# A change to a kernel

A Trainium2 kernel in Tile. Each change is traced through the code before it is run; then its result is given, and at the end why.

## The inputs

From the reference program:

~~~python
D_MODEL = 1024
BATCH = 1
SEQ = 1024
DEPTH = 2
CTX_LEN = 256
GRID_W = 64
N_MIXERS = 3
EPS = 1e-6
D_FF = 4 * D_MODEL
ATTN_HEADS = 8
ATTN_HD = D_MODEL // ATTN_HEADS // 2
ATTN_VD = 2 * ATTN_HD
QK_COLS = ATTN_HEADS * 2 * ATTN_HD
V_COLS = ATTN_HEADS * ATTN_VD
Q_BLOCK = 128
ROPE_BASE = 10000.0
S5_GROUP = 16
S5_GROUPS = D_MODEL // S5_GROUP
S5_STATE = 64
S5_CHUNK = 128
LRU_BW = 256
LRU_WIDTH = ((4 * D_MODEL // 3 + LRU_BW - 1) // LRU_BW) * LRU_BW
LRU_BLOCKS = LRU_WIDTH // LRU_BW
LRU_C = 8.0
CONV_W = 4
CONV_LEFT = 2
kernel_name = "hybrid_diffattn_s5_rglru_ctxprefix"
~~~

The reference program's inputs, by name, type and shape:

~~~text
x: float32 [1, 1024, 1024]
c: float32 [1, 1024]
ctx: float32 [1, 256, 1024]
c_ctx: float32 [1024]
ada_w: float32 [2, 1024, 6144]
ada_b: float32 [2, 6144]
norm_g: float32 [2, 4, 1024]
mlp_w1: float32 [2, 1024, 4096]
mlp_w2: float32 [2, 4096, 1024]
attn_w_qkv: float32 [1, 1024, 3072]
attn_w_o: float32 [1, 1024, 1024]
attn_lambda: float32 [1, 4, 64]
attn_subln: float32 [1, 128]
s5_a_re: float32 [1, 2, 64, 64]
s5_a_im: float32 [1, 2, 64, 64]
s5_b_re: float32 [1, 2, 64, 64, 16]
s5_b_im: float32 [1, 2, 64, 64, 16]
s5_c_re: float32 [1, 2, 64, 16, 64]
s5_c_im: float32 [1, 2, 64, 16, 64]
s5_log_dt: float32 [1, 2, 64]
s5_d: float32 [1, 1024]
s5_w_glu: float32 [1, 1024, 2048]
lru_w_in: float32 [0, 1024, 3072]
lru_conv_w: float32 [0, 4, 1536]
lru_conv_b: float32 [0, 1536]
lru_w_gate: float32 [0, 2, 2, 6, 256, 256]
lru_b_gate: float32 [0, 2, 2, 1536]
lru_a_param: float32 [0, 2, 1536]
lru_w_out: float32 [0, 1536, 1024]
~~~

## The kernel

This version passes the check below. Parts that the changes do not touch are left out, as marked.

~~~python
import numpy as np
import concourse.bass as bass
import concourse.tile as tile
from concourse import mybir
F32 = mybir.dt.float32
F32R = mybir.dt.float32r
I32 = mybir.dt.int32
AF = mybir.ActivationFunctionType
ALU = mybir.AluOpType
AX = mybir.AxisListType
KB = 256
EPS = 1e-6
# ... lines 13 to 46 left out
class Ring:
    def __init__(self, items):
        self.items, self.i = list(items), -1
    def next(self):
        self.i += 1
        return self.items[self.i % len(self.items)]
class Prog:
    def __init__(self, tc, I, out, dbg=None, stop=None):
        self.tc, self.nc, self.I, self.out = tc, tc.nc, I, out
# ... lines 56 to 58 left out
    def dma(self, out, in_):
        return self.nc.sync.dma_start(out=out, in_=in_)
# ... lines 61 to 66 left out
    def rv(self, off, *dims):
        return self.view(self.R, off, dims)
# ... lines 69 to 72 left out
    def bank(self, i, n=512):
        return self.PS[:, i * 512 : i * 512 + n]
# ... lines 75 to 81 left out
    def drain(self):
        while self.bg:
            self.step()
    def stages(self, fns, gap=None):
        at = max([self.epi_at] + [at + len(f) for at, f in self.epi]) if gap is None else self.epi_at
# ... lines 87 to 97 left out
    def mm3(self, out, ah, al, bh, bl, first, last, **kw):
        mm = self.nc.tensor.matmul
        mm(out, ah, bh, start=first, stop=False, **kw)
        mm(out, ah, bl, start=False, stop=False, **kw)
        mm(out, al, bh, start=False, stop=last, **kw)
# ... lines 103 to 115 left out
    def setup(self):
        nc, I = self.nc, self.I
# ... lines 118 to 124 left out
        rows, rows2, rows3 = self.fv(0, 128), self.fv(0.5, 128)[0:96], self.fv(1, 128)[0:64]
# ... lines 126 to 134 left out
        self.dma(rows[0:8, :], I["c"].rearrange("o (k p) -> (o k) p", p=128))
        self.dma(rows[8:16, :], I["c_ctx"].rearrange("(k p) -> k p", p=128))
        b = self.misc.next()
        nc.tensor.transpose(b[:, 0:16], rows[0:16, :], self.ident[0:16, 0:16])
# ... lines 139 to 188 left out
    def ada_half_load(self, ws, l, seg, half):
        c0 = 1024 * seg + 512 * half
        for kk, w in enumerate(ws):
            self.dma(w, self.I["ada_w"][l].rearrange("(k p) n -> p k n", p=128)[:, 2 * kk : 2 * kk + 2, c0 : c0 + 512])
# ... lines 193 to 218 left out
    def row_bc(self, dst, l, seg, m):
        self.dma(dst, self.rowd[l, seg, m].partition_broadcast(128))
# ... lines 221 to 237 left out
    G_TOK = (512, 512, 256)
# ... lines 239 to 243 left out
    def to_feature(self, tiles, A, B, hi, lo, banks, tmps, k, eng=None, act=False):
        nc = self.nc
        b = banks.next()
        n = 128 * len(tiles)
        for i, t in enumerate(tiles):
# ... lines 249 to 257 left out
    def v_norm(self, g):
        tiles = []
# ... lines 260 to 262 left out
        for x in xs:
            for sl in range(2):
                r = self.rms(x[:, sl], self.f0(4.5, 1024))
                self.nc.gpsimd.tensor_scalar(x[:, sl], x[:, sl], r, 1.0, ALU.mult, ALU.mult)
                tiles.append(x[:, sl])
        return tiles
    def phase_v(self):
        nc, I = self.nc, self.I
# ... lines 271 to 274 left out
        banks = [Ring([self.bank(i) for i in b]) for b in ((4, 6), (4, 6, 7), (4, 6, 7))]
        proj = Ring([self.bank(i) for i in range(4)])
        wr = [(self.rv(51 - 8 * i, 2, 512), self.rv(55 - 8 * i, 2, 512)) for i in range(4)]
        wt = [(hi[:, j], lo[:, j]) for hi, lo in wr for j in range(2)]
        wq = I["attn_w_qkv"][0].rearrange("(k p) n -> p k n", p=128)
        stg = Ring([self.rv(x, 2, 512) for x in (19, 23)])
# ... lines 281 to 289 left out
        def feature(g, k, eng=None):
            m = 1 if g == 2 else 0
            self.to_feature(tiles[g], A[:, m], B[:, m], self.hT[g][0], self.hT[g][1], banks[g], tmps[g], k, eng, k % 2 == 1)
        def product(b, g, i, k, ks=range(8)):
            hh, hl = (t[:, k, 128 * i : 128 * i + 128] for t in self.hT[g])
            self.mm3(b, hh, hl, wt[k][0], wt[k][1], k == ks[0], k == ks[-1])
        def out(b, nb, g, i):
            kt = (2 + 4 * g + i) if g < 2 else i
            s = stg.next()
            nc.scalar.activation(s[:, 0], b, AF.Copy)
            nc.vector.tensor_tensor(s[:, 1], b, s[:, 0].bitcast(F32), ALU.subtract)
            for h in range(2):
                self.dma(self.Vd[4 * nb : 4 * nb + 4, h, :, kt].rearrange("h p e -> p h e"),
                         s[:, h].bitcast(F32).rearrange("p (h e) -> p h e", h=4))
        tiles = [self.v_norm(0)]
        acc = self.bank(5)
        for half in range(2):
            for seg in (1, 0):
                self.ada_half(0, seg, half, self.bank(5 if seg else 7))
            kk = range(2 * half, 2 * half + 2)
            weights(load(self.raw, 0, kk), kk, [nc.vector if half else nc.gpsimd] * 2)
        self.raw = Ring([self.wv(4 * i, 1024) for i in range(3)])
        self.bg = [self.interleave([self.ada(0, seg, acc) for seg in (2, 3, 4)] + [self.rows_out(0, acc)],
                                   [self.s5_prep()])]
        bs = [proj.next() for _ in range(4)]
        for k in range(8):
            feature(0, k, nc.vector)
            for i in range(4):
                product(bs[i], 0, i, k)
        tiles.append(self.v_norm(1))
        for i in range(4):
            out(bs[i], 0, 0, i)
        for k in range(8):
            feature(1, k)
            self.step()
        tiles.append(self.v_norm(2))
        raws = load(Ring([self.f0(32.5, 1024), self.f0(36.5, 1024)]), 1, (3, 2))
        tok = [(g, i) for g in range(3) for i in range(len(self.G_TILES[g]))]
        for nb in range(2):
            for n, (g, i) in enumerate(tok[4 * (1 - nb) :]):
                if nb == 0 and n < 2:
                    for k in range(4 * n, 4 * n + 4):
                        feature(2, k)
                b = proj.next()
                ks = range(7, -1, -1) if (nb, n) in ((0, 5), (1, 0)) else range(8)
                for k in ks:
                    product(b, g, i, k, ks)
                if nb == 0 and n == 1:
                    raws += load(Ring([self.fv(0, 1024), self.fv(4, 1024)]), 1, (1, 0))
                elif nb == 0 and n == 5:
                    weights(raws, range(3, -1, -1), [None] * 4)
                out(b, nb, g, i)
                if nb and n == 1:
                    queries = self.b_start()
                if nb and n:
                    next(queries, None)
                self.step(6 if nb and n else 7)
        self.drain()
        for _ in queries:
            pass
    def proj_weights(self, h, T):
        wq = self.I["attn_w_qkv"][0].rearrange("(k p) n -> p k n", p=128)
        raw = shaped(self.raw.next(), (8, 128))
        self.dma(raw, wq[:, :, 1024 * T + 128 * h : 1024 * T + 128 * h + 128])
        wt = []
        def split(half):
            hi, lo = self.wr.next()
            self.split(hi, lo, raw[:, 4 * half : 4 * half + 4], self.nc.gpsimd)
            wt.extend((hi[:, j], lo[:, j]) for j in range(4))
            return wt
        return split
    def proj_group(self, h, T, g, wt):
        nc = self.nc
        n, c0 = self.G_TOK[g], (256, 768, 0)[g]
        b = self.qb.next()[:, 0:n]
        scale = 1.0 if T else -0.125
        t = slice(c0 - 256, c0 + 256)
        hT = self.hT[g]
        q, sw, qc, s = self.rq, self.rs, self.rc, self.stg[:, :, 0:n]
        def product(k):
# ... lines 370 to 378 stand in the diff
            out()
        def evac():
            nc.scalar.activation(q, b, AF.Copy, scale=scale)
            nc.vector.scalar_tensor_tensor(qc, b, scale, self.cosT[:, t], ALU.mult, ALU.mult)
            for j in range(4):
                self.dma(sw[32 * j : 32 * j + 32], q[32 * (j ^ 1) : 32 * (j ^ 1) + 32])
        def sine():
            nc.gpsimd.tensor_tensor(sw, sw, self.sinT[:, t], ALU.mult)
        def add():
            nc.vector.tensor_tensor(qc, qc, sw, ALU.add)
        def store():
            self.split(s[:, 0], s[:, 1], qc)
            out()
        return [product(k) for k in range(8)], [direct] if g == 2 else [evac, None, sine, add, store]
    def lam_setup(self):
        nc, I = self.nc, self.I
        t, pr = self.fv(0, 256), self.fv(1, 2, 64)
        self.dma(t, I["attn_lambda"].rearrange("o a b -> o (a b)").to_broadcast((128, 256)))
        t4 = shaped(t, (2, 2, 64))
        nc.vector.tensor_tensor(pr, t4[:, :, 0], t4[:, :, 1], ALU.mult)
        st = self.lamc = self.cst.tile([128, 12], F32, name="lamc")
        nc.vector.tensor_reduce(st[:, 0:2], pr, AX.X, ALU.add)
        nc.scalar.activation(st[:, 2:4], st[:, 0:2], AF.Exp)
        nc.scalar.activation(st[:, 4:6], st[:, 2:4], AF.Ln)
        nc.vector.tensor_tensor(st[:, 4:6], st[:, 0:2], st[:, 4:6], ALU.subtract)
        nc.vector.tensor_scalar(st[:, 4:6], st[:, 4:6], 1.0, None, ALU.add)
        nc.vector.tensor_tensor(st[:, 2:4], st[:, 2:4], st[:, 4:6], ALU.mult)
        nc.vector.tensor_tensor(st[:, 6:7], st[:, 3:4], st[:, 2:3], ALU.subtract)
        nc.vector.tensor_scalar(st[:, 6:7], st[:, 6:7], -0.2, None, ALU.add)
        self.neglam = st[:, 6:7]
        self.dma(st[:, 7:8], I["attn_subln"].rearrange("o e -> e o"))
        nc.vector.tensor_scalar(st[:, 7:8], st[:, 7:8], 0.8, None, ALU.mult)
# ... lines 411 to 436 stand in the diff
            for c in range(2):
                ts(p[c], self.PS[:, 1280 * c : 1280 * c + 1280], 1.0, None, ALU.mult, ALU.min, accum_out=sm[:, c : c + 1])
    def exps(self, u, c, p, sm, s0, sn):
        nc = self.nc
        if u == 0:
            for t in range(2):
                x = p[c][:, 256 * t : 256 * t + 256]
                nc.scalar.activation(x, x, AF.Exp, bias=sm[:, 2 * t + c : 2 * t + c + 1], scale=-1.0,
                                     accum_out=(sn if c else s0)[:, t : t + 1])
        else:
            nc.scalar.activation(p[c], p[c], AF.Exp, bias=sm[:, c : c + 1], scale=-1.0,
                                 accum_out=sn[:, 0:1] if c else s0[:, u + 1 : u + 2])
    def combine(self, u, p, s0, sn):
        v = self.nc.vector
        for t in range(2 if u == 0 else 1):
            q = t if u == 0 else u + 1
            v.reciprocal(sn[:, 2:3], sn[:, t : t + 1])
            v.scalar_tensor_tensor(sn[:, 3:4], s0[:, q : q + 1], sn[:, 2:3], self.neglam, ALU.mult, ALU.mult)
            k = slice(256 * t, 256 * t + 256) if u == 0 else slice(0, 1280)
            v.scalar_tensor_tensor(p[0][:, k], p[1][:, k], sn[:, 3:4], p[0][:, k], ALU.mult, ALU.add)
    def w_part(self, u, w, n, tb):
        if u == 0:
            for kt in range(2):
                for t in range(2):
                    self.nc.tensor.transpose(tb[:, 256 * kt + 128 * t : 256 * kt + 128 * t + 128],
                                             w[:, 256 * t + 128 * kt : 256 * t + 128 * kt + 128], self.ident)
            return shaped(tb, (2, 256)), self.wT[0][:, 0:2], self.wT[1][:, 0:2]
        k0, k1 = ((0, 4), (4, 6), (6, 10))[n]
        for kt in range(k0, k1):
            self.nc.tensor.transpose(tb[:, 128 * (kt - k0) : 128 * (kt - k0) + 128],
                                     w[:, 128 * kt : 128 * kt + 128], self.ident)
        qs = slice(128 * ((u - 1) % 2), 128 * ((u - 1) % 2) + 128)
        return shaped(tb[:, 0 : 128 * (k1 - k0)], (k1 - k0, 128)), self.wT[0][:, k0:k1, qs], self.wT[1][:, k0:k1, qs]
    def w_evac(self, tb, hi, lo, direct):
        nc = self.nc
        if direct:
            nc.scalar.activation(hi, tb, AF.Copy)
            nc.vector.tensor_tensor(lo, tb, hi.bitcast(F32), ALU.subtract)
        else:
            m, n = tb.shape[1:]
            t = shaped(self.wraw.next()[:, 0 : m * n], (m, n))
            nc.scalar.activation(t, tb, AF.Copy)
            nc.gpsimd.tensor_scalar(hi, t, 1.0, 0.0, ALU.mult, ALU.add)
            nc.gpsimd.tensor_tensor(lo, t, hi.bitcast(F32), ALU.subtract)
    def manual(self):
        nc = self.nc
        return self.tc.manual_schedule(engines={nc.tensor.engine, nc.vector.engine, nc.scalar.engine, nc.gpsimd.engine})
    AHEAD = {0: ((1, 2), (1, 0)), 2: ((1, 1),), 3: ((0, 2),), 5: ((0, 0),), 7: ((0, 1),)}
    def b_start(self):
        self.rq, self.rs, self.rc = self.fv(0, 512), self.fv(2, 512), self.fv(4, 512)
        self.cosT, self.sinT = self.wv(8, 1024), self.wv(12, 1024)
        self.raw = Ring([self.wv(0, 1024), self.wv(4, 1024)])
        self.wr = Ring([(self.rv(4 * i, 4, 128), self.rv(4 * i + 2, 4, 128)) for i in range(3)])
        self.stg = self.rv(12, 2, 512)
        self.qb = Ring([self.bank(i) for i in (4, 5)])
        splits = [self.proj_weights(0, 1), self.proj_weights(0, 0)]
        self.dma(self.cosT, self.I["cos_t"])
        self.dma(self.sinT, self.I["sin_t"])
        post = []
        for split, T in zip(splits, (1, 0)):
            split(0)
            wt = split(1)
            for g in (2, 0, 1):
                products, rest = self.proj_group(0, T, g, wt)
                for f in products:
                    f()
                for f in post:
                    f()
                rest[0]()
                post = rest[2:]
                yield
        for f in post:
            f()
    def phase_b(self):
        nc, mm = self.nc, self.nc.tensor.matmul
        p0 = Ring([self.view(self.F1, 5 * i, (1280,)) for i in range(2)])
        p1 = self.view(self.F1, 10, (1280,))
        self.wraw = Ring([self.view(self.F1, 15 + 2 * i, (512,)) for i in range(3)])
        o = self.fv(6, 256)
        sq = self.adat
# ... lines 517 to 523 stand in the diff
        def load_k(h, c):
            K = loaded[h, "k", c] = self.rv(0, 1280) if (h, c) == (7, 1) else Kr.next()
            for k0, k1 in ((0, 256), (256, 1280)):
                self.dma(K[:, k0:k1].bitcast(F32), self.Kd[h % 2, c, :, k0:k1])
        def load_v(h):
            V = loaded[h, "v"] = Vr.next(), Vr.next()
            for j in range(2):
                self.dma(V[j].bitcast(F32), self.Vd[h, j])
# ... lines 532 to 541 stand in the diff
            last = 2 if pair == 0 else 10
            for kt in range(last):
                self.mm3(pb[:, 0:256], V[0][:, kt], V[1][:, kt], self.wT[0][:, kt], self.wT[1][:, kt],
                         kt == 0, kt == last - 1)
        hst = self.fv(7, 3, 8, 10)
        def pair_out(h, pair):
            d = o7[pair % 2] if h == 7 else o
            nc.scalar.activation(d, pb[:, 0:256], AF.Copy)
            nc.gpsimd.tensor_tensor(sq, d, d, ALU.mult)
            if h < 7:
                self.dma(self.od[h, :, 256 * pair : 256 * pair + 256], d)
        def pair_sums(h, pair):
            for i in range(2):
                mm(pb[:, 256 + i : 257 + i], sq[:, 128 * i : 128 * i + 128], self.ones, start=True, stop=True)
            nc.scalar.activation(hst[:, 1, h, 2 * pair : 2 * pair + 2], pb[:, 256:258], AF.Copy)
        def norm_calc(h, q0=0, q1=10):
            tmp, v, rs = (hst[:, j, h, q0:q1] for j in range(3))
            nc.vector.tensor_tensor(tmp, tmp, tmp, ALU.mult)
            nc.vector.tensor_scalar(tmp, tmp, EPS, None, ALU.mult)
            nc.vector.scalar_tensor_tensor(v, v, 1.0 / 128, tmp, ALU.mult, ALU.add)
            return lambda: self.rsqrt(rs, v)
        nob, nrb = self.wv(4, 256), self.wv(5, 256)
        nhi, nlo = self.wv(6, 256).bitcast(F32R), self.wv(7, 256).bitcast(F32R)
        def norm_rows(h):
            nc.tensor.transpose(pb[0:10, 384:512], hst[:, 2, h], self.ident)
            rT = nrb[0:10, 0:128]
            nc.scalar.activation(rT, pb[0:10, 384:512], AF.Copy)
            self.dma(self.rsd[h], rT)
        def norm_load(h, pair):
            self.dma(nob, self.od[h, :, 256 * pair : 256 * pair + 256])
            self.dma(nrb, self.rsd[h, 2 * pair : 2 * pair + 2].rearrange("a b -> (a b)").partition_broadcast(128))
        def norm_pair(h, pair):
            nc.vector.scalar_tensor_tensor(nob, nob, self.sg, nrb, ALU.mult, ALU.mult)
            self.split(nhi, nlo, nob, nc.gpsimd)
            for j, t in enumerate((nhi, nlo)):
                self.dma(self.on[h, j, :, 256 * pair : 256 * pair + 256], t.bitcast(F32))
        cols7 = ((2, 0), (0, 0), (0, 256), (1, 0), (1, 256))
        buf6 = [(nob, nrb), (self.wv(6, 256), self.wv(7, 256))]
        pairs6 = {6: (0, 1), 7: (2, 3), 8: (4,)}
        def load6(u):
            for (ob, rb), pair in zip(buf6, pairs6[u]):
                self.dma(ob, self.od[6, :, 256 * pair : 256 * pair + 256])
                self.dma(rb, self.rsd[6, 2 * pair : 2 * pair + 2].rearrange("a b -> (a b)").partition_broadcast(128))
        def norm6(u):
            for (ob, rb), pair in zip(buf6, pairs6[u]):
                g, c0 = cols7[pair]
                nc.vector.scalar_tensor_tensor(ob, ob, self.sg, rb, ALU.mult, ALU.mult)
                self.split(self.oT[g][0][:, 6, c0 : c0 + 256], self.oT[g][1][:, 6, c0 : c0 + 256], ob, nc.gpsimd)
        o7 = [self.fv(1 + i, 256) for i in range(2)]
        diag, ones = self.fv(3, 2, 128), self.fv(0, 128)
        def norm7(pair):
            b = pb[:, 256:512]
            newton = norm_calc(7, 2 * pair, 2 * pair + 2)
            g, c0 = cols7[pair]
            def diagonals():
                newton()
                for i in range(2):
                    nc.gpsimd.tensor_scalar(diag[:, i], self.ident, hst[:, 2, 7, 2 * pair + i : 2 * pair + i + 1], 1.0,
                                            ALU.mult, ALU.mult)
            def norm():
                mm(b, ones, diag.rearrange("p a b -> p (a b)"), start=True, stop=True)
                t = o7[pair % 2]
                nc.vector.scalar_tensor_tensor(t, t, self.sg, b, ALU.mult, ALU.mult)
                self.split(self.oT[g][0][:, 7, c0 : c0 + 256], self.oT[g][1][:, 7, c0 : c0 + 256], t, nc.gpsimd)
            return diagonals, norm
        wsums, wt6 = Ring([self.wv(0, 512), self.wv(2, 512)]), []
        wregs = [(self.view(t, x, (2, 512)), self.view(t, x + 4, (2, 512))) for t, x in ((self.R1, 0), (self.R, 8), (self.R, 36))]
        wraw6 = [shaped(self.wv(x, 1024), (2, 512)) for x in (0, 8, 12)]
        def wload6(j):
            wo = self.I["attn_w_o"][0].rearrange("(k p) n -> p k n", p=128)
            self.dma(wraw6[j], wo[:, 2 * j : 2 * j + 2, 0:512])
        def wsplit6(j):
            hi, lo = wregs[j]
            self.split(hi, lo, wraw6[j], nc.gpsimd)
            wt6.extend((hi[:, i], lo[:, i]) for i in range(2))
        def beside7(u):
            if u == 0:
                self.oT = self.hgroups()
                nc.vector.memset(ones, 1.0)
            if u < 2:
# ... lines 622 to 630 stand in the diff
            b = self.bank(i - 6 if 6 < i < 8 else 7)
            def product(k):
                hh, hl = (t[:, k, c0 : c0 + 128] for t in self.oT[g])
                return lambda: self.mm3(b, hh, hl, wt6[k][0], wt6[k][1], k == 0, k == 5)
            def out():
                wsum = wsums.next()
                nc.scalar.activation(wsum, b, AF.Copy)
                self.dma(self.wod[i], wsum)
            return [product(k) for k in range(6)], [out]
        wo_order = [8, 9] + list(range(8))
        self.qb = Ring([self.bank(7)])
        load_k(0, 0)
        load_k(0, 1)
        load_q(0, 0)
        load_q(0, 1)
        load_v(0)
        units = [(h, u) for h in range(8) for u in range(9)]
        prev, todo, sums, post, tail, run7 = None, [], [], [], [], []
        split = self.proj_weights(1, 1)
        split(0)
        wts = {1: split(1)}
        def next_post():
            f = post.pop(0) if post else None
            if f:
                f()
        ready = []
        def evac():
            while ready:
                self.w_evac(*ready.pop(0))
        with self.manual():
            for n in range(72 + 5):
                h, u = units[n] if n < 72 else (8, 9)
                front = n < 72
                groups = []
                pv = todo.pop(0)[1:] if todo and todo[0][0] == n else None
                late = pv and pv[1]
                parts = 3 if prev and prev[1] else 1 if prev else 0
                if front and n - 6 >= 9 and (n - 6) % 9 < 5 and (n - 6) // 9 < 7:
                    norm_load((n - 6) // 9 - 1, (n - 6) % 9)
                if h == 7 and u > 5:
                    load6(u)
                if front:
                    K = loaded[h, 'k', 0], loaded[h, 'k', 1]
                    pair = (u + 1) // 2
                    Q = loaded[h, pair]
                    s0 = hst[:, 0, h]
                    p, sn, sm = (p0.next(), p1), self.stat.next(), self.stat.next()
                    if u == 5 and h < 7:
                        load_v(h + 1)
                        load_k(h + 1, 0)
                    if u % 2 == 0 and u < 8 and (h, pair + 1) not in loaded:
                        load_q(h, pair + 1)
                    if h < 7:
                        groups = [self.proj_group(h + 1, *a, wts[a[0]]) for a in self.AHEAD.get(u, ())]
                    if len(groups) == 2:
                        for f in groups[0][0] + groups[0][1]:
                            f()
                    self.scores(u, Q, K)
                    if u == 8 and h < 7:
                        load_k(h + 1, 1)
                        load_q(h + 1, 0)
                        load_q(h + 1, 1)
                    self.maxima(u, p, sm)
                if front:
                    if h < 7:
                        if u == 0:
                            qsplit = self.proj_weights(h + 1, 0)
                        if u == 5 and h < 6:
                            ksplit = self.proj_weights(h + 2, 1)
                if 65 <= n < 75:
                    groups = [wo_group(wo_order[n - 65])]
                fills = [[], [], []]
                if h >= 7 and groups:
                    fills = [groups[0][0][i : i + 2] for i in (0, 2, 4)]
                elif groups:
                    fills = [groups[-1][0][i:j] for i, j in (((0, 4), (4, 8), (8, 8)) if u == 3 else ((0, 3), (3, 6), (6, 8)))]
                if pv:
                    values(*pv)
                for part in range(3):
                    if part < parts:
                        tb = pb[:, 256:512] if part == 1 else self.bank(7 if part == 2 and not groups else 5)
# ... lines 712 to 798 left out
    def s5_prep(self):
        nc, I = self.nc, self.I
# ... lines 801 to 867 left out
        def to_cols(rows, T, c0, n):
            for i in range(0, n, 4):
                b = self.misc.next()
                m = min(4, n - i)
                for j in range(m):
                    nc.tensor.transpose(b[:, 128 * j : 128 * j + 128],
                                        rows[:, i + j].rearrange("p a b -> p (a b)"), self.ident)
                nc.scalar.activation(T[:, :, c0 + i : c0 + i + m], b[:, 0 : 128 * m].rearrange("p (c x) -> p x c", c=m),
# ... lines 876 to 878 left out
        def rotate():
            for c in (slice(0, 8), slice(8, 16)):
# ... lines 881 to 920 left out
        for m in (1, 2, 4):
            src = slice(1, 1 + m)
            dst = slice(1 + m, 1 + 2 * m)
# ... lines 924 to 927 left out
            tt(pr[:, dst], ta, tb, ALU.subtract)
            tt(ta, pr[:, src], fi, ALU.mult)
            tt(tb, pi[:, src], fr, ALU.mult)
            tt(pi[:, dst], ta, tb, ALU.add)
            yield
        for j, p in enumerate((pr, pi)):
# ... lines 934 to 952 left out
    def s5_tables(self, o, w, acc, acc2):
        nc, I = self.nc, self.I
        v, tt = nc.vector, nc.vector.tensor_tensor
        ins = [(y(x, 4, 34), y(x + 0.5625, 4, 32), y(x + 1.0625, 4, 32))
# ... lines 957 to 966 left out
        def load(i):
            x0 = 4 * todo[i]
            for dst, src in zip(ins[i % 3], (self.tpd, self.tcd, self.tbd)):
                self.dma(dst, src[:, x0 : x0 + 4])
        def matrices(i):
            (tp, tc_, tb_), W, XT, q = ins[i % 3], Wr[i % 2], XTr[i % 2], todo[i]
# ... lines 973 to 982 left out
        def products(i):
            tb_, W, XT, Xs, q = ins[i % 3][2], Wr[i % 2], XTr[i % 2], Xr[i % 2], todo[i]
# ... lines 985 to 995 left out
            if q % 2:
                for j in range(4):
                    dst = self.kd[x0 - 4 : x0 + 4].rearrange("(y j) c n -> j c y n", j=4)[j]
                    self.dma(dst, Ks[32 * j : 32 * j + 16])
        def lags(c):
            ys = slice(2 * c, 2 * c + 2)
# ... lines 1002 to 1056 left out
    def phase_c(self):
        nc, I = self.nc, self.I
# ... lines 1059 to 1062 left out
        wr = Ring([self.rv(4 * i, 2, 512) for i in range(12)])
        x0 = (I["x"][0], I["ctx"][0])
        A, B = self.modc[:, 0, 4], self.modc[:, 0, 3]
        yb = Ring([self.bank(i) for i in range(4)])
        tb = Ring([self.bank(5), self.bank(6)])
# ... lines 1068 to 1099 left out
        for nb in range(2):
# ... lines 1101 to 1108 left out
            for g in order:
                for i in self.G_TILES[g]:
                    y = yb.next()
                    i0 = 128 * (i - self.G_TILES[g][0])
                    hh, hl = (x[:, :, i0 : i0 + 128] for x in self.oT[g])
                    k0 = 0 if nb else 6
                    for k in range(k0, 8):
                        self.mm3(y, hh[:, k], hl[:, k], wt[k][0], wt[k][1], k == k0, k == 7)
# ... lines 1117 to 1125 left out
    PRODUCTS = (("A11", "B11", "P"), ("S1", "T1", "R"), ("S2", "T2", "P"), ("S4", "B22", "R"), ("S3", "T3", "P"),
                ("A12", "B21", "Q"), ("A22", "T4", "P"))
    def second_group(self, feature, tmps, off):
        raw = {}
        def one(k):
# ... lines 1131 to 1141 left out
        self.T = {j: (self.rv(off + 16 * j - 16, 4, 512), self.rv(off + 16 * j - 8, 4, 512)) for j in (1, 2, 3)}
        self.stages([lambda k=k, f=f: f(k) for i in range(4) for k, f in ((i, one), (i + 4, one), (i, sums))])
    def blocks(self):
        B = {}
        for g, t in enumerate(self.hT):
# ... lines 1147 to 1167 left out
    def load1(self, l, f, ring):
        w1 = self.I["mlp_w1"][l].rearrange("(k p) n -> p k n", p=128)
        raws = [ring.next() for _ in range(2)]
        for c, r in enumerate(raws):
# ... lines 1172 to 1195 left out
    def pair_products(self, w, B, mb, tmps, emit):
# ... lines 1197 to 1199 left out
        sums = {"S4": ("S2", 0, 1), "S3": ("S1", 1, 1), "A12": ("A11", 0, 0)}
        for n, x, bank in self.PRODUCTS:
            b = banks[bank]
# ... lines 1203 to 1218 left out
    def down(self, y, acc, hid, w, first, parts=1):
        nc = self.nc
        for nb in range(2):
            n = slice(512 * nb, 512 * nb + 512)
            for j, (h, lo) in enumerate(hid):
# ... lines 1224 to 1233 left out
    def mlp0_head(self):
        B = self.B = self.blocks()
        raw, ring = Ring([self.wv(8 + 2 * i, 512) for i in range(4)]), Ring([self.rv(48 + 4 * i, 2, 512) for i in range(4)])
        mb = Ring([self.bank(i) for i in (4, 7, 0, 1, 2, 3)])
        tmps = Ring([self.fv(32 + 2 * i, 512) for i in range(4)])
        for gs in ((2, 0), (1,)):
            if 1 in gs:
                self.advance()
            for f in range(self.HEAD):
                w = [self.halves(r, ring.next()) for r in self.load1(0, f, raw)]
                for g in gs:
                    n = self.G_TOK[g]
# ... lines 1246 to 1251 left out
    def mlp0_up(self):
        B, fu = self.B, lambda off, n: self.view(self.FU, off, (n,))
        raw = Ring([self.wv(2 * i, 512) for i in range(8)])
        ring = Ring([self.rv(48 + 4 * i, 2, 512) for i in range(4)] + [self.view(self.R3, 4 * i, (2, 512)) for i in range(7)])
        acc, mb = self.bank(3), Ring([self.bank(i) for i in (0, 1, 2, 4, 5, 6, 7)])
# ... lines 1257 to 1273 left out
        self.drain()
    def mlp0_start(self):
# ... lines 1276 to 1284 left out
        self.yb = Ring([self.PS[:, x : x + 1024] for x in (2048, 3072, 0)])
        self.bg = [self.s5_phases(40), self.s5_tables(40, 0, self.bank(3), self.bank(2))]
# ... lines 1287 to 1297 left out
    def load_hid(self, q, g):
        for j, (h, lo) in enumerate(self.hid_at(q, g)):
            r = self.hraw.next()[:, 0 : self.G_TOK[g]]
            self.dma(r, self.hidd[g][4 * q + j])
            self.split(h, lo, r)
    def mlp0_group(self, q, g, after):
        for n, i in enumerate(self.G_TILES[g]):
            tk = slice(128 * n, 128 * n + 128)
# ... lines 1306 to 1308 left out
    def mlp0_down(self):
# ... lines 1310 to 1314 left out
        self.drain()
# ... lines 1316 to 1332 left out
    def mlp0_rows(self, m):
        rd = lambda x: self.view(self.RD, x, (1024,)).bitcast(F32)
        rows = [self.wv(12, 1024), rd(24), rd(28)] if m else [self.wv(x, 1024) for x in (0, 4, 8)]
        for t, (l, seg) in zip(rows, ((0, 5), (1, 1), (1, 0))):
            self.row_bc(t, l, seg, m)
        self.m0rows = rows
# ... lines 1339 to 1354 left out
    def transposed(self, pr, q):
        y = self.fv(8 * pr, 2, 1024).rearrange("p s (g c) -> p g s c", c=16)[:, 16 * q : 16 * q + 16]
        c0 = 0 if pr == 4 else 32 + 32 * pr
        self.nc.vector.transpose(self.u_view()[:, 16 * q : 16 * q + 16, c0 : c0 + 32], y)
    def m0_tile(self, i):
# ... lines 1360 to 1362 left out
        y, junk = self.yacc[i], self.PS[:, 1024:2048]
# ... lines 1364 to 1366 left out
        def squares(row, eng):
            nc.scalar.activation(junk, y, AF.Square, scale=1.0 / 32, accum_out=ms)
            eng.tensor_tensor(w, y, row, ALU.mult)
# ... lines 1370 to 1384 left out
    def rms2(self, src, eps=EPS):
        nc = self.nc
        st = self.stat.next()
        for h in range(2):
            nc.scalar.activation(self.bank(3), src[:, 512 * h : 512 * h + 512], AF.Square, scale=1.0 / 32,
# ... lines 1390 to 1393 left out
    def s5(self):
        nc = self.nc
        v, act, pool, mm = nc.vector, nc.scalar, nc.gpsimd, nc.tensor.matmul
# ... lines 1397 to 1432 left out
        def xbank(n, d, j):
            b = 1024 * ((4 * n + 2 * d + j) % 3)
            return self.PS[:, b : b + 1024]
        def inputs(n, d):
            X = slots[n % 2][0] if n else shaped(x_first, (2, 4, 192))
            cols = slice(0, 160) if d == 0 else slice(32, 192)
            for j in range(2):
                b = xbank(n, d, j)
                for i in range(4):
                    o = 512 * (i // 2) + 160 * (i % 2)
                    mm(b[:, o : o + 160], X[:, d, i, 64 * j : 64 * j + 128], U[:, 4 * n + i, cols], start=True, stop=True)
        def rotate(n, d):
            (Ps, Pc), (t1, t2) = phs[(2 * n + d) % 3], ts[d][n % 2]
            for j, (t, P) in enumerate(((t1, Pc), (t2, Ps))):
# ... lines 1447 to 1457 left out
        def back(eng, n, d, j):
# ... lines 1459 to 1462 left out
            h = slice(31, 159)
            eng.tensor_tensor(o, ts[d][n % 2][1][:, :, h], (Ps if j else Pc)[:, :, h], ALU.mult)
        def outputs(n):
            X, W1, T, W2, _ = slots[n % 2]
            for i in range(4):
                o = self.bank(6 + n % 2)[:, 128 * i : 128 * i + 128]
                mm(o, U[:, 4 * n + i, 32:160], T[:, i], start=True, stop=False)
                for d in range(2):
                    for j, W in enumerate((W1, W2)):
                        mm(o, cs[d][n % 2][j][:, i], W[:, d, i], start=False, stop=d == 1 and j == 1)
# ... lines 1473 to 1479 left out
        for t, c0, w in ((A0, 0, 10), (B0, 5 * KB, 16)):
            self.dma(t, self.ptd[:, c0 : c0 + 128 * w].rearrange("p (d x w) -> p d x w", d=2, w=w)[:, :, 0:4])
# ... lines 1482 to 1485 left out
        with self.manual():
# ... lines 1487 to 1496 left out
            for n in range(19):
                run, m = n < 16, n - 2
                gelu = 0 <= m < 16
                bank, other = self.bank(6 + n % 2), self.bank(7 - n % 2)
                y = shaped(bank, (4, 8, 16))
# ... lines 1502 to 1547 left out
                for i, (a, b) in enumerate(mods):
                    if n == b:
                        self.ada_half_products(halves[i % 2 if i > 2 else 0], 1, 2 + i // 2, i % 2, self.PS[:, 1856:1984])
                if n + 1 < 16:
                    phase(n + 1, 1)
                if 3 <= n < 19:
                    tr((n - 3) // 2, 1 - n % 2, bank)
                for i, (a, b) in enumerate(mods):
# ... lines 1556 to 1561 left out
            tr_out(7, 1, bank)()
    def glu(self):
        nc, I = self.nc, self.I
        wr = Ring([self.rv(4 * i, 2, 512) for i in range(14)])
        y1 = [self.fv(4 * i, 1024) for i in range(8)]
        G = self.fv(32, 1024)
        for _ in self.rows_out(1, self.bank(3)):
# ... lines 1569 to 1572 left out
        yb = Ring([self.bank(i) for i in (0, 1, 2, 4)])
# ... lines 1574 to 1576 left out
        for g in range(2):
            for nb in range(4):
# ... lines 1579 to 1586 left out
                for t in range(4 * g, 4 * g + 4):
                    b = yb.next()
                    tk = slice(128 * (t % 4), 128 * (t % 4) + 128)
                    hh, hl = self.gT[g]
                    for k in range(8):
                        self.mm3(b, hh[:, k, tk], hl[:, k, tk], wt[k][0], wt[k][1], k == 0, k == 7)
# ... lines 1593 to 1597 left out
            if g == 0:
                self.glu_done(0, y1, G, spare, tmps, Ring([self.bank(6), self.bank(7)]))
        self.advance()
        self.glu_done(1, y1, G, [self.fv(36, 1024)] + spare[1:], tmps, Ring([self.bank(3)]))
    def glu_done(self, g, y1, G, xs, tmps, tb):
# ... lines 1603 to 1618 left out
        tiles = range(4 * g, 4 * g + 4)
        for t, x in zip(tiles, xs):
            finish(t, x)
        feature = lambda k, tmps: self.to_feature([y1[t] for t in tiles], A, B, *self.hT[g], tb, tmps, k, act=k % 2 == 1)
# ... lines 1623 to 1625 left out
        self.second_group(feature, Ring([self.fv(x, 512) for x in (40, 36, 38, 32, 34)]), 0)
    RUNS = ((0, True), (1, True), (0, False), (1, False), (0, False), (1, True), (0, False))
    def mlp1_up(self):
        nc = self.nc
        slots = [self.rv(x, 2, 512) for x in (56, 60, 64, 68, 72, 48, 52)] + [self.hv(64 + 4 * i, 2, 512) for i in range(4)]
# ... lines 1631 to 1633 left out
        mb = Ring([self.bank(i) for i in banks])
# ... lines 1635 to 1682 left out
    def mlp1_start(self):
        free = self.banks1[:4]
        self.sets = [[self.bank(i) for i in x] for x in (free, [i for i in range(8) if i not in free])]
# ... lines 1686 to 1688 left out
        self.K = None
# ... lines 1690 to 1693 left out
    def w2_block(self, dst, fp, j, h):
        f = 2 * fp + j
        self.dma(dst, self.I["mlp_w2"][1, 128 * f : 128 * f + 128, 512 * h : 512 * h + 512])
    def mlp1_load(self, s):
# ... lines 1698 to 1703 left out
        elif n == 0:
            self.w2_block(self.K[0][fp], fp, 0, 0)
            if fp > 11:
                self.w2_block(self.K[0][fp - 12], fp - 12, 0, 0)
        elif n in (2, 5):
            self.w2_block(self.K[1][fp], fp, 1, 1 if n == 2 else 0)
        self.raws[s] = a, b
    def mlp1_prep(self, s):
# ... lines 1712 to 1714 left out
        if s >= 4:
            k1, k3 = (k[fp] for k in self.K)
            if n == 1:
                tt(k1, b, k1, ALU.subtract)
            elif n in (2, 6):
                tt(k1, k3, k1, ALU.subtract)
            elif n == 4:
                tt(k3, k3, b, ALU.subtract)
            b = k3 if n in (3, 4, 5) else k1
        self.ops[s] = self.halves(a, self.slots.next()), self.halves(b, self.slots.next())
    def mlp1_down(self):
        nc = self.nc
        v, act = nc.vector, nc.scalar
        self.K = [[self.view(k, 2 * j, (512,)) for j in range(16)] for k in (self.K1, self.K3)]
        C = [self.view(self.F5, 4 * i, (1024,)) for i in range(8)]
        lo, hi = slice(0, 512), slice(512, 1024)
# ... lines 1731 to 1733 left out
        def products(s, t):
            n, fp = divmod(s, 16)
            a, w = self.ops[s]
            bank, new = self.RUNS[n]
            tk = slice(128 * t, 128 * t + 128)
            self.mm3(self.sets[bank][t], a[:, 0, tk], a[:, 1, tk], w[:, 0], w[:, 1], new and fp == 0, fp == 15,
                     skip_group_check=True)
        def evac(n, t):
            b = self.sets[self.RUNS[n][0]][t]
            dst = (C[t][:, lo], C[4 + t][:, hi], C[t][:, hi], C[t][:, hi], C[4 + t][:, hi], C[t][:, lo], None)[n]
            if n < 3:
                act.activation(dst, b, AF.Copy)
            elif n < 6:
                v.tensor_tensor(dst, dst, b, ALU.add)
# ... lines 1748 to 1768 left out
    def mlp1_done(self, t, y, b, late=None):
# ... lines 1770 to 1772 left out
        hs = slice(0, 512), slice(512, 1024)
# ... lines 1774 to 1793 left out
    def run(self):
        tc = self.tc
        pool = lambda name, **kw: tc.tile_pool(name=name, bufs=1, **kw)
        with pool("cst") as self.cst, pool("psp", space=bass.MemoryType.PSUM) as psp, \
             pool("drp", space=bass.MemoryType.DRAM) as drp, pool("hp") as hp:
            dt = lambda name, *shape: drp.tile(list(shape), F32, name=name)
            self.PS = psp.tile([128, 4096], F32, name="PS")
            self.Kd, self.Qd = dt("Kd", 2, 2, 128, 1280), dt("Qd", 2, 2, 128, 1280)
            self.Vd = dt("Vd", 8, 2, 128, 10, 128)
            self.od, self.on, self.rsd = dt("od", 7, 128, 1280), dt("on", 6, 2, 128, 1280), dt("rsd", 7, 10, 128)
# ... lines 1804 to 1808 left out
            self.hidd = [dt(f"hidd{g}", 32, 128, n) for g, n in enumerate(self.G_TOK)]
# ... lines 1810 to 1817 left out
            self.misc = Ring([self.bank(i) for i in range(6, 8)])
            with pool("r0") as rp, pool("fc") as cp:
# ... lines 1820 to 1830 left out
                for g in range(3):
                    for j in range(2):
                        self.dbg(f"oT{g}{j}", self.oT[g][j].bitcast(F32))
# ... lines 1834 to 1870 left out
            with pool("k1") as k1, pool("k3") as k3, pool("f5") as fp, pool("r5") as rp:
                self.K1, self.K3 = k1.tile([128, 32 * KB], F32, name="K1"), k3.tile([128, 32 * KB], F32, name="K3")
# ... lines 1873 to 1903 left out
~~~

## The check

Each version is built for the chip and then run in the instruction-level simulator with its race detector on. The run must end, and the outputs must be finite and agree with the reference within bounds. A version can fail by a data race, a semaphore race, a deadlock, NaN or inf, wrong values, a read of memory that it has not written, or a refusal by the build. The simulator fills memory that was never written with NaN and refuses most reads of bytes that still belong to an earlier tile. Tile gives a tile its slot at its first write; tiles of one tag take their slots in the order in which the code first writes them, while other ready work may be reordered; a deadlock over slots is found when the kernel is built.

## Change 1, to the kernel above

~~~diff
--- before.py
+++ after.py
@@ -370,9 +370,7 @@
             return lambda: self.mm3(b, wt[k][0], wt[k][1], hT[0][:, k], hT[1][:, k], k == 0, k == 7)
         def out():
             dst = self.Kd if T else self.Qd
-            for c in range(2):
-                self.dma(dst[h % 2, c, :, c0 : c0 + n].rearrange("(l r) n -> r l n", l=2),
-                         s[64 * c : 64 * c + 64].bitcast(F32))
+            self.dma(dst[h % 2, :, :, c0 : c0 + n].rearrange("l p n -> p l n"), s.bitcast(F32))
         def direct():
             nc.scalar.activation(s[:, 0], b, AF.Copy, scale=scale)
             nc.vector.scalar_tensor_tensor(s[:, 1], b, scale, s[:, 0].bitcast(F32), ALU.mult, ALU.subtract)
@@ -411,26 +409,34 @@
         self.sg = st[:, 7:8]
         self.ones = st[:, 8:9]
         nc.vector.memset(self.ones, 1.0)
+    TERMS = ((0, 0), (0, 1), (1, 0))
     def scores(self, u, Q, K):
         mm = self.nc.tensor.matmul
+        def both(qs, keys, outs):
+            made = {}
+            for n, (i, j) in enumerate(self.TERMS):
+                for c in range(2):
+                    rows = slice(64 * c, 64 * c + 64)
+                    k0, k1 = keys[c]
+                    made[c, n] = mm(self.PS[:, outs[c] : outs[c] + k1 - k0], Q[rows, i, qs], K[j][rows, k0:k1],
+                                    start=n == 0, stop=n == 2)
+            return made
         if u == 0:
             for t in range(2):
-                for c in range(2):
-                    o = self.PS[:, 512 * t + 256 * c : 512 * t + 256 * c + 256]
-                    for r in range(2):
-                        mm(o, Q[:, c, r, 128 * t : 128 * t + 128], K[c][:, 0:256], start=r == 0, stop=r == 1)
+                both(slice(128 * t, 128 * t + 128), ((0, 256), (0, 256)), (512 * t, 1024 + 512 * t))
             return
         qs = slice(128 * ((u - 1) % 2), 128 * ((u - 1) % 2) + 128)
-        for c in range(2):
-            for k0, k1 in (((0, 512), (512, 1024), (1024, 1280)), ((0, 256), (256, 768), (768, 1280)))[c]:
-                for r in range(2):
-                    mm(self.PS[:, 1280 * c + k0 : 1280 * c + k1], Q[:, c, r, qs], K[c][:, k0:k1], start=r == 0, stop=r == 1)
+        made = [both(qs, keys, (keys[0][0], 1280 + keys[1][0]))
+                for keys in (((1024, 1280), (256, 768)), ((0, 512), (768, 1280)), ((512, 1024), (0, 256)))]
+        self.tc.add_manual_dep(made[2][1, 0].ins, made[0][0, 2].ins.name,
+                               mybir.DependencyInfo(mybir.DependencyClass.Sync, mybir.DependencyReason.DATA),
+                               reason="one bank, two row tiles")
     def maxima(self, u, p, sm):
         ts = self.nc.vector.tensor_scalar
         if u == 0:
             for t in range(2):
                 for c in range(2):
-                    i = 512 * t + 256 * c
+                    i = 512 * t + 1024 * c
                     ts(p[c][:, 256 * t : 256 * t + 256], self.PS[:, i : i + 256], 1.0, None, ALU.mult, ALU.min,
                        accum_out=sm[:, 2 * t + c : 2 * t + c + 1])
         else:
@@ -517,7 +523,7 @@
         self.raw = Ring([self.wv(0, 1024)])
         Kr = Ring([self.view(self.R1, 5 * i, (1280,)) for i in range(3)])
         Vr = Ring([self.rv(36 + 5 * i, 10, 128) for i in range(3)] + [self.view(self.R1, 15, (10, 128))])
-        Qr = Ring([self.rv(51 + 4 * i, 2, 2, 256) for i in range(2)])
+        Qr = Ring([self.rv(51 + 2 * i, 2, 256) for i in range(2)])
         self.wT = self.rv(16, 10, 256), self.rv(26, 10, 256)
         pb = self.bank(6)
         loaded = {}
@@ -532,10 +538,7 @@
         def load_q(h, pair):
             Q = Qr.next()
             cols = slice(256 * pair, 256 * pair + 256)
-            self.dma(Q[:, :, 0].bitcast(F32), self.Qd[h % 2, :, :, cols].rearrange("c r n -> r c n"))
-            for hl in range(2):
-                self.dma(Q[64 * hl : 64 * hl + 64, :, 1].bitcast(F32),
-                         self.Qd[h % 2, :, 64 - 64 * hl : 128 - 64 * hl, cols].rearrange("c r n -> r c n"))
+            self.dma(Q.bitcast(F32), self.Qd[h % 2, :, :, cols].rearrange("l p n -> p l n"))
             loaded[h, pair] = Q
         def values(h, pair):
             V = loaded[h, "v"]
@@ -622,9 +625,9 @@
                 wsplit6(u + 1)
             for g, k0, k1 in {0: ((2, 0, 6),), 1: ((0, 0, 3),), 2: ((0, 3, 6),), 3: ((1, 0, 3),), 4: ((1, 3, 6),)}.get(u, ()):
                 c0 = (256, 768, 0)[g]
-                for k in range(k0, k1):
-                    for j in range(2):
-                        self.dma(self.oT[g][j][:, k].bitcast(F32), self.on[k, j, :, c0 : c0 + self.G_TOK[g]])
+                for j in range(2):
+                    self.dma(self.oT[g][j][:, k0:k1].bitcast(F32),
+                             self.on[k0:k1, j, :, c0 : c0 + self.G_TOK[g]].rearrange("k p n -> p k n"))
         def wo_group(i):
             g = 2 if i > 7 else i // 4
             c0 = 128 * (i - self.G_TILES[g][0])
~~~

### Trace

1. The hunks, in order.
- `out()` in `proj_group`: one DMA replaces two; `Kd`/`Qd` index 1 changes meaning from component `c` to hi/lo `l`.
- `scores`: new `TERMS` and `both`; three matmuls per output with 64-row contraction, row tile 0 for `c=0`, row tile 64 for `c=1`; PSUM banks 0 to 4; one manual Sync edge.
- `maxima`: for `u == 0` reads at `512*t + 1024*c`.
- `Qr`: shape (2, 256) at `rv` offsets 51 and 53.
- `load_q`: one DMA.
- `beside7`: the `on` loads are merged over `k0:k1`.

2. New DRAM layout. `s` is `stg[:, :, 0:n]`, shape [128, 2, n], with `s[:, 0]` hi and `s[:, 1]` lo. The destination `dst[h % 2, :, :, c0:c0+n]` is [2, 128, n], rearranged "l p n -> p l n" to [128, 2, n]. Shapes agree. Groups write columns 256..768, 768..1280 and 0..256, all 1280. So `Kd[h%2, 0]` is hi, `Kd[h%2, 1]` is lo, and partitions 0-63 and 64-127 are the two components. `load_k(h, c)` is unchanged and now yields `K[0]` hi and `K[1]` lo. `load_q` gives `Q[p, l, 256]`. Every byte read is written by `out()`.

3. Arithmetic. `TERMS` gives Qhi·Khi, Qhi·Klo, Qlo·Khi over `rows` of component `c`. The old code had four terms, lo·lo included; the dropped one is second order, as `mm3` defines the product by these three terms. `Q[rows, i, qs]` is [64, 128], `K[j][rows, k0:k1]` is [64, at most 512], both starting at partition `64*c`; the output has 128 partitions. Values are consistent.

4. Legality. The Trainium skill, "TensorE: Matmul & The Clock Gate", states that the row tile follows the start partition of `lhsT`/`rhs`, at 0/32/64/96. Starts 0 and 64 fit, and both operands start together. Each output is at most 512 fp32. Whether float32r operands are restricted under row tiling, the Trainium skill does not say; this stays open.

5. `u == 0`. Outputs: t=0: c0 at 0..256 (bank 0), c1 at 1024..1280 (bank 2); t=1: c0 at 512..768 (bank 1), c1 at 1536..1792 (bank 3). `maxima` reads `512*t + 1024*c` = 0, 1024, 512, 1536, matching. No bank is written by both row tiles within this unit, and no two open groups share a bank.

6. `u > 0`, by hand.
- `made[0]`: c0 keys 1024..1280 to PS 1024..1280 (bank 2); c1 keys 256..768 to PS 1536..2048 (bank 3).
- `made[1]`: c0 to 0..512 (bank 0); c1 keys 768..1280 to 2048..2560 (bank 4).
- `made[2]`: c0 keys 512..1024 to 512..1024 (bank 1); c1 keys 0..256 to 1280..1536 (bank 2).
No output crosses a bank, and PS 0..2560 is fully covered at `1280*c + key`, which `maxima` reads. Bank 2 is written by row tile 0 (`made[0]`) and row tile 64 (`made[2]`).

7. Is bank 2 ordered? The Trainium skill, "PSUM — Partial Sum Buffer", states that different row tiles may not write one bank at once and that software must synchronise them. The edge makes `made[2][1, 0]`, the first row-64 write to bank 2, wait with `DependencyClass.Sync` on `made[0][0, 2]`, the last row-0 write there. Which argument is the waiter? The first is passed as an instruction and the second as a name; read as "first depends on the named one", the edge points back in program order and cannot deadlock. Read the other way, an earlier PE instruction would wait on a later one inside `manual()`, a cycle. The printed lines do not define the direction; the choice of first-later and last-earlier fits the first reading. Matmuls complete in program order, so `made[0][0, 0]` and `[0, 1]` are covered too.

8. Written-bits in bank 2. `made[2][1, 0]` has `start=True` and clears the bits of the whole bank. The `made[0]` group has stopped by then; its data stays readable. The interleaved groups of each `both` sit in different banks (2/3, 0/4, 1/2), so no open group loses its bits.

9. Across units. Unit n+1 writes PS 1024..1280 from row tile 0, while unit n last wrote 1280..1536 from row tile 64. `maxima` of unit n reads 0..1280 (c=0), then 1280..2560 (c=1) on VectorE. The new write overlaps the c=0 read and shares bank 2 with the c=1 read; Tile serialises two engines on one bank, so it waits for the c=1 read, which itself waited for the row-64 writes. For `u = 0` to `u = 1`: row-64 wrote 1024..1280, VectorE read it, and the row-0 write follows that read. For `u = 8` to `u = 0`: the row-64 write at 1024..1280 follows the c=0 read of the row-0 data. The chain is closed through VectorE in all three cases.

10. Other PE neighbours. Full-height matmuls and transposes use banks 5, 6, 7 in `phase_b`; `scores` stays in banks 0 to 4. `wo_group` takes banks 7 and `i - 6 = 1` for i=7, which is `wo_order[9]`, n=74, after the last `scores` at n=71. `b_start` uses banks 4 and 5 before VectorE and ScalarE evacuate them, and the first bank-4 score write waits on those reads.

11. K ring lifetime. `Kr` has three slots: h0 takes slots 0, 1; `load_k(1, 0)` at u=5 takes slot 2; `load_k(1, 1)` at u=8, traced after `self.scores`, takes slot 0, whose hi data was last read by that `scores`. `load_k(2, 0)` at h=1, u=5 takes slot 1, last used by head 0. Both K tiles are read in each unit, as before, and the overwrite is a tracked write-after-read. `Kd[(h+1)%2]` is produced at u=0 and u=2, ahead of the u=5 load of hi; the exact point of the deferred `store` lies in lines 712 to 798, left out. Each old group also wrote both indices, so the dependency of each load is the same set of three stores.

12. Q ring. Slots occupy 51..53 and 53..55, inside the former 51..59. At u=8 (pair 4, slot 0 for h=0: loads 0,1,2,3,4 alternate), `load_q(h+1, 0)` takes slot 1 and `load_q(h+1, 1)` slot 0, both after `scores`. The order of loads is untouched.

13. Merged `on` loads. `on[k0:k1, j, :, c0:c0+G]` rearranges to [128, k, G]; `oT[g][j][:, k0:k1]` has that shape. Indices stay below 6, the partition dim leads on the SBUF side, and the bytes are those loaded before.

14. Weighing. Layout, values, bank bounds and written-bits close. The riskiest new access is the row-64 write to PS 1280..1536 in bank 2 beside the row-0 write to 1024..1280, closed by the `add_manual_dep` Sync edge. Residual risks are the edge direction and a build rule on 64-row float32r matmuls. The version should pass.

Verdict before the run: it passes the check (chance of passing: 70 in 100).

### Result

The version failed with a data race.

~~~text
PsumBankConflict: PSUM bank conflict (core 0): PE WRITE(PS_66) and the earlier PE WRITE(PS_66) both use PSUM bank 2, partitions 0-31, and nothing orders them: the earlier instruction is PE instruction #1091 and engine PE is only synchronized with PE instructions through #1062. PSUM collision: two Tensor Engine matmuls from different row tiles (stationary operands at SBUF partitions 0 and 64, tiling mode 64x128) write the same PSUM bank quadrant (partitions 0-127 and 0-127) without ordering. The PE array runs different row tiles of one tiling mode concurrently; on trn2 this is NRT error 1004 (PSUM_COLLISION) at 4 or more fp32 columns per matmul and silently wrong sums at 1-2 columns.
Prior Instruction I-1918 :  PE Matmult out=[dt.float32@PS_66_set+1024:[[4096, 128], [1, 256]]] in=[dt.float32r@R1_1811_set+1024:[[5120, 64], [1, 256]], dt.float32r@R0_105_set+13824:[[15104, 64], [1, 128]]] start_tensor_calc=False stop_tensor_calc=True tile_size=(64, 128) tile_position=(0, 0) 
Current Instruction I-1927 :  PE Matmult out=[dt.float32@PS_66_set+1280:[[4096, 128], [1, 256]]] in=[dt.float32r@R1_1811_set+327680:[[5120, 64], [1, 256]], dt.float32r@R0_105_set+980224:[[15104, 64], [1, 128]]] start_tensor_calc=True stop_tensor_calc=False tile_size=(64, 128) tile_position=(64, 0) 
~~~

## Trying a fix

The message pairs two PE writes in PSUM bank 2. I-1918, PE instruction #1091, has `tile_position=(0, 0)`, PS 1024..1280 and stop True: `made[0][0, 2]`. I-1927, at (64, 0) and PS 1280..1536 with start True, is `made[2][1, 0]`. Q at 13824 is 54 * 256, the lo half of slot 1, so this is the first `u == 1`. PE is synchronised only through #1062, likely the last score of `u == 0`, seen through VectorE. Thus `add_manual_dep`, naming exactly this pair, produced no effective wait; Tile leaves TensorE pairs on one bank to queue order. Five banks cannot separate two spans of 1280 columns, and banks 5 to 7 are in use. The repair must supply a real wait: a VectorE read of the first write, in the shared bank, traced before the second.

~~~diff
--- before.py
+++ after.py
@@ -411,15 +411,13 @@
         nc.vector.memset(self.ones, 1.0)
     TERMS = ((0, 0), (0, 1), (1, 0))
-    def scores(self, u, Q, K):
+    def scores(self, u, Q, K, sm):
         mm = self.nc.tensor.matmul
         def both(qs, keys, outs):
-            made = {}
             for n, (i, j) in enumerate(self.TERMS):
                 for c in range(2):
                     rows = slice(64 * c, 64 * c + 64)
                     k0, k1 = keys[c]
-                    made[c, n] = mm(self.PS[:, outs[c] : outs[c] + k1 - k0], Q[rows, i, qs], K[j][rows, k0:k1],
-                                    start=n == 0, stop=n == 2)
-            return made
+                    mm(self.PS[:, outs[c] : outs[c] + k1 - k0], Q[rows, i, qs], K[j][rows, k0:k1],
+                       start=n == 0, stop=n == 2)
         if u == 0:
             for t in range(2):
@@ -427,9 +425,8 @@
             return
         qs = slice(128 * ((u - 1) % 2), 128 * ((u - 1) % 2) + 128)
-        made = [both(qs, keys, (keys[0][0], 1280 + keys[1][0]))
-                for keys in (((1024, 1280), (256, 768)), ((0, 512), (768, 1280)), ((512, 1024), (0, 256)))]
-        self.tc.add_manual_dep(made[2][1, 0].ins, made[0][0, 2].ins.name,
-                               mybir.DependencyInfo(mybir.DependencyClass.Sync, mybir.DependencyReason.DATA),
-                               reason="one bank, two row tiles")
+        for n, keys in enumerate((((1024, 1280), (256, 768)), ((0, 512), (768, 1280)), ((512, 1024), (0, 256)))):
+            if n == 2:
+                self.nc.vector.tensor_scalar(sm[:, 2:3], self.PS[:, 1279:1280], 1.0, None, ALU.mult)
+            both(qs, keys, (keys[0][0], 1280 + keys[1][0]))
     def maxima(self, u, p, sm):
         ts = self.nc.vector.tensor_scalar
@@ -689,5 +686,5 @@
                         for f in groups[0][0] + groups[0][1]:
                             f()
-                    self.scores(u, Q, K)
+                    self.scores(u, Q, K, sm)
                     if u == 8 and h < 7:
                         load_k(h + 1, 1)
~~~

The VectorE read of PS column 1279 waits for `made[0][0, 2]`; the first row-64 write to bank 2 must then wait for that read, since Tile serialises two engines on one bank. PE is thereby synchronised past #1091. For `u > 0` the printed code leaves `sm[:, 2:3]` unused, and `u == 0` shows that the column exists. The risks are a wait not taken for disjoint columns of one bank and a later fault so far hidden; both look smaller than the fault cured. Chance of passing: 77 in 100.

The patched version passed the check.

The run confirms that one VectorE read of the shared bank, traced before the third `both`, removes the race; nothing was run on a chip. The patch cures the fault: bank 2's row-64 writes now wait for that read, which itself waits for the row-0 write. "this is the first `u == 1`" does not follow from 13824 alone: `u == 5` of head 0 reads slot 1 at the same offset.

## Why change 1 failed

The rule comes from the message and from the Trainium skill, "PSUM — Partial Sum Buffer", which agree: different row tiles of one tiling mode must not write one bank quadrant at once, and software must order them. Before the change, `scores` contracted over all 128 rows, so it had one row tile and queue order was enough. Why `add_manual_dep` had no effect is not shown; likely an edge between two TensorE instructions yields queue order only.

On a chip (not run) an overlap would raise `PSUM_COLLISION`; whether these two overlap, with eight matmuls between them, is not settled.

The trace in hindsight. Step 7 found the right bank and the right pair, then closed it wrongly: "The edge makes `made[2][1, 0]` ... wait with `DependencyClass.Sync` on `made[0][0, 2]`". It assumed that a dependency edge between two instructions of one engine becomes a completion wait, and doubted only the direction. Step 14 repeated this as "closed by the `add_manual_dep` Sync edge".

The printed code showed the warning signs. Both ends are `self.nc.tensor.matmul`, both row tiles write the single tile `self.PS`, and no drain or reader on another engine stands between them, unlike the cross-unit cases that step 9 closed through `maxima`. Tile gives two TensorE instructions queue order only, and nothing printed says that the edge changes that. The suspicion should have stayed open and ranked first as a bank conflict.

The counts in steps 5, 6, 10 and 12 hold on recount. The float32r concern of step 4 did not occur: the build accepted 64-row matmuls.

To carry over. When a change splits matmuls into row tiles, list the PSUM banks that each tile writes; where two tiles of one tiling mode share a bank and a quadrant of it, count the writes as ordered only where the later one really waits for the earlier one to complete, for example on a semaphore, after a TensorE drain, or through another engine's access to that bank. The manual dependency edge between the two matmuls gave no such wait here.
